# A change to a kernel

A Trainium2 kernel in raw Bass. Each change is traced through the code before it is run; then its result is given, and at the end why.

## The inputs

From the reference program:

~~~python
D_MODEL = 1024
BATCH = 1
SEQ = 256
DEPTH = 1
DEC_BATCH = 8
DEC_SEQ = 1
PAST_LEN = 1024
PAGE_SIZE = 128
CONV_WIDTH = D_MODEL // 4
CONV_K = 3
ATTN_HEAD_DIM = 64
ATTN_HEADS = (D_MODEL - CONV_WIDTH) // ATTN_HEAD_DIM
ATTN_WIDTH = ATTN_HEADS * ATTN_HEAD_DIM
D_MIX = CONV_WIDTH + ATTN_WIDTH
D_IN_PROJ = 3 * CONV_WIDTH + 3 * ATTN_WIDTH
DILATED_PATTERNS = ((128, 1), (512, 4), (2048, 16))
WINDOW_MAX = max(w for w, _ in DILATED_PATTERNS)
ATTN_SCALE = 1.0 / math.sqrt(ATTN_HEAD_DIM)
N_BUCKETS = 32
MAX_DISTANCE = WINDOW_MAX
MEM_TOKENS = 256
MEM_HEADS = 4
MEM_HEAD_DIM = D_MODEL // MEM_HEADS
MEM_WIDTH = MEM_HEADS * MEM_HEAD_DIM
MEM_SCALE = 1.0 / math.sqrt(MEM_HEAD_DIM)
N_EXPERTS = 32
TOP_K = 4
D_FF = D_MODEL
SWIGLU_LIMIT = 7.0
SWIGLU_ALPHA = 1.702
EXPERT_BLOCK = 128
LN_EPS = 1e-5
DEEPNORM_ALPHA = (2 * DEPTH) ** 0.25
DEEPNORM_BETA = (8 * DEPTH) ** -0.25
NEG_INF = -1e30
kernel_name = 'hymba_conv_dilated_attn_moe_decoder_step'
~~~

The reference program's inputs, by name, type and shape:

~~~text
x_prompt: float32 [1, 256, 1024]
x_sample: float32 [8, 1, 1024]
mem_prompt: float32 [1, 256, 1024]
cache_win_k: float32 [1, 8, 1024, 12, 64]
cache_win_v: float32 [1, 8, 1024, 12, 64]
state_conv: float32 [1, 8, 2, 256]
cache_mem_k: float32 [1, 8, 256, 4, 256]
cache_mem_v: float32 [1, 8, 256, 4, 256]
rel_bias_table: float32 [32, 12]
w_in: float32 [1, 1024, 3072]
w_conv: float32 [1, 3, 256]
w_out: float32 [1, 1024, 1024]
ln1_g: float32 [1, 1024]
ln1_b: float32 [1, 1024]
w_mem_q: float32 [1, 1024, 1024]
w_mem_k: float32 [1, 1024, 1024]
w_mem_v: float32 [1, 1024, 1024]
w_mem_o: float32 [1, 1024, 1024]
ln2_g: float32 [1, 1024]
ln2_b: float32 [1, 1024]
w_router: float32 [1, 1024, 32]
b_router: float32 [1, 32]
w_gate_up: float32 [1, 32, 1024, 2048]
b_gate_up: float32 [1, 32, 2048]
w_down: float32 [1, 32, 1024, 1024]
b_down: float32 [1, 32, 1024]
ln3_g: float32 [1, 1024]
ln3_b: float32 [1, 1024]
~~~

## The kernel

This version passes the check below. Parts that the changes do not touch are left out, as marked.

~~~python
import math
from contextlib import ExitStack
import numpy as np
import concourse.bass as bass
from concourse import mybir
F32 = mybir.dt.float32
BF16 = mybir.dt.bfloat16
F32R = mybir.dt.float32r
I32 = mybir.dt.int32
ALU = mybir.AluOpType
ACT = mybir.ActivationFunctionType
AX = mybir.AxisListType
P = 128
D = 1024
DC = D // P
NP_ = 256
NS = 8
T = NP_ + NS
TCH = [(0, P), (P, P), (2 * P, NS)]
CW = 256
H = 12
E = 64
AW = H * E
HP = H // 2
NPROJ = 3 * CW + 3 * AW
MH = 4
MT = 256
NX = 32
TOPK = 4
SLOTS = 64
# ... lines 31 to 37 left out
ROWB = (4, 0)
# ... lines 39 to 51 left out
    half = 16
# ... lines 53 to 63 left out
    parts["iota"] = np.tile(np.arange(1, SLOTS + 1), (P, 2))
    own = np.zeros((P, NS * H))
# ... lines 66 to 86 left out
    rows = lambda i: [("qb", i), ("wk", 2 * i), ("wk", 2 * i + 1)]
# ... lines 88 to 105 left out
def decoder_layer(nc, x_prompt, x_sample, mem_prompt, cache_win_k, cache_win_v, state_conv, cache_mem_k,
# ... lines 107 to 110 left out
    with ctx:
        def sem(name):
            return ctx.enter_context(nc.semaphore(name))
# ... lines 114 to 120 left out
        arena = ctx.enter_context(nc.sbuf_tensor("arena", [P, ARENA], F32))
# ... lines 122 to 125 left out
        nswi = ctx.enter_context(nc.sbuf_tensor("nswi", [1, 4], I32))
        ps = ctx.enter_context(nc.psum_tensor("ps", [P, 8, 512], F32))
        psf = ps[:, :, :].rearrange("p b n -> p (b n)")
# ... lines 129 to 137 left out
        def view(a, *dims):
            n = int(np.prod(dims))
            v = arena[:, a:a + n] if a < ARENA else late[:, a - ARENA:a - ARENA + n]
            if len(dims) == 2:
                return v.rearrange("p (a b) -> p a b", a=dims[0])
            if len(dims) == 3:
                return v.rearrange("p (a b c) -> p a b c", a=dims[0], b=dims[1])
            return v
        a_const = region(NCONST)
        cst = view(a_const, NCONST)
        def con(name):
            a, n = CONST_AT[name]
            return cst[:, a:a + n]
        ident = con("ident")
# ... lines 152 to 154 left out
        def tiny(n):
            a = cut[0]
            cut[0] += n
            assert cut[0] <= 700
            return small[:, a:a + n]
        a_xT = region(DC * T)
        xT = view(a_xT, DC, T)
        a_xh = region(3 * D)
        xh = view(a_xh, 3, D)
        a_bgu = region(2 * D)
        bgu3 = view(a_bgu, D).bitcast(BF16)
        xs3 = view(a_bgu + D, D // 2).bitcast(BF16)
# ... lines 167 to 209 left out
        gcol, bcol = ([par[:, 6 + DC * (2 * i + j):6 + DC * (2 * i + j) + DC] for i in range(2)] for j in range(2))
        par_rows = view(a_xh + D + 384, P)
        mx, nm, sm, rs = (tiny(4).rearrange("p (a b) -> p a b", a=2) for _ in range(4))
        ssm = tiny(8)
        stats = tiny(36).rearrange("p (t n) -> p t n", t=3)
        mv = tiny(6).rearrange("p (t n) -> p t n", t=3)
        rstd = tiny(6).rearrange("p (t n) -> p t n", t=3)
# ... lines 217 to 223 stand in the diff
        dself = tiny(H)
        pick_s = tiny(NS)
        mean_w = tiny(P)
        squares_s = tab8[:, 0:DC * NS].rearrange("p (c n) -> p c n", c=DC)
        sums_s = tab8[:, DC * NS:(DC + 2) * NS].rearrange("p (k n) -> p k n", k=2)
        part_s = xh[:, 2, :]
        x_s = xT[:, :, NP_:T]
        a_low = a_small + cut[0]
        tiny(P)
        beforeb, onesb = (arena[:, a_low + 64 * i:a_low + 64 * i + 64].bitcast(BF16) for i in range(2))
        one3 = tiny(NX)
        m0 = a_proj
        xTe = view(m0, DC, P)
# ... lines 237 to 240 left out
        actT = view(m0 + 3072, 4, P)
        yb = view(m0 + 3584, 2, 512)
        wr = view(m0 + 4608, DC, NX)
# ... lines 244 to 265 stand in the diff
        yo = view(a_tail, 3, D)
        landed = [sem(f"landed{s}") for s in range(RING)]
# ... lines 268 to 271 left out
        s_par = sem("s_par")
        s_late = sem("s_late")
# ... lines 274 to 276 left out
        s_kvst = sem("s_kvst")
# ... lines 278 to 294 left out
        s_bt = sem("s_bt")
        s_bt_out = sem("s_bt_out")
# ... lines 297 to 313 left out
        s_xs = sem("s_xs")
# ... lines 315 to 320 left out
        s_first = sem("s_first")
        s_yz = sem("s_yz")
# ... lines 323 to 325 left out
        s_sc = sem("s_sc")
# ... lines 327 to 352 left out
        s_sq = sem("s_sq")
        s_xh = sem("s_xh")
# ... lines 355 to 368 stand in the diff
        s_yo = sem("s_yo")
        s_g3d = sem("s_g3d")
        dve_own = sem("dve_own")
        e_sel = sem("e_sel")
        e_selg = sem("e_selg")
# ... lines 374 to 379 stand in the diff
        e_u2 = sem("e_u2")
        e_sig = sem("e_sig")
# ... lines 382 to 386 left out
        e_dn = sem("e_dn")
# ... lines 388 to 394 left out
        e_pos = sem("e_pos")
# ... lines 396 to 468 left out
        def by_unit(v):
            return v.rearrange("p (u s q) -> p u s q", u=DC // 2, s=2)
        def every_second(v):
            return v.rearrange("p (u q s) -> p u s q", u=DC // 2, s=2)
# ... lines 473 to 583 left out
        def _(pool):
# ... lines 585 to 589 left out
            nc.gpsimd.tensor_copy(tab8[0:NX + 1, :].rearrange("p (b h) -> p b h", b=NS),
                                  tab[0:NX + 1, :].unsqueeze(1).broadcast_to((NX + 1, NS, H))).then_inc(s_zero, 1)
            pool.dma_start(par_rows[0:6, :], w_conv[0].rearrange("k (c p) -> (k c) p", p=P)).then_inc(s_par, 16)
# ... lines 593 to 600 stand in the diff
            pool.wait_ge(s_bt_out, 1)
            pool.dma_start(scratch_bias, b_row[0:H, :].unsqueeze(1).broadcast_to((H, SHIFTS, 384))).then_inc(
# ... lines 603 to 644 left out
            pool.wait_ge(s_qscr, 32)
            for i in MEM_PAIRS:
# ... lines 647 to 660 stand in the diff
            nc.gpsimd.tensor_tensor(y1, y1, g3[:, 0, :], ALU.mult).then_inc(s_y1, 1)
            pool.wait_ge(s_y1, 1)
            nc.gpsimd.tensor_tensor(y1, y1, g3[:, 1, :], ALU.add).then_inc(s_y1, 1)
        @block.scalar
        def _(act):
# ... lines 666 to 732 left out
            def sample_exp(k, n, own_score):
# ... lines 734 to 736 left out
                if own_score:
                    nc.scalar.activation(es[0:n, 256:257], ssm[0:n, 0:1], ACT.Exp,
                                         bias=ssm[0:n, 2:3]).then_inc(s_sex, 1)
            def sample_av_out(k, width):
                for g in range(2):
                    act.wait_ge(s_sav, 2 * k + g + 1)
                    nc.scalar.copy(avs[:, g, 0:width], psf[:, 2048 + 1024 * g:2048 + 1024 * g + width]).then_inc(
                        s_sav_out, 1)
            def layer_norm(k):
# ... lines 746 to 756 stand in the diff
                    nc.scalar.activation(xT[:, c, 0:NP_], ps[:, 2 + c % 4, 0:NP_], ACT.Identity,
                                         bias=bcol[k][:, c:c + 1], scale=gcol[k][:, c:c + 1]).then_inc(s_lt_out, 1)
            def last_layer_norm():
                for i, t in enumerate(LORDER):
# ... lines 761 to 763 left out
                    if i == 0:
                        act.wait_ge(s_mr, 4 + 1)
                        nc.scalar.activation(yo[0:n, t, :], psf[0:n, 512 * LASTB[t]:512 * LASTB[t] + D],
                                             ACT.Identity, bias=mv[0:n, t, 1:2], scale=rstd[0:n, t, 1:2]).then_inc(
# ... lines 768 to 774 stand in the diff
                dense_out(n, mqT[:, n - 40, 0:NP_], NP_, 1.0 / 16)
            for h in range(H, H + MH + 2):
                if h < H + MH:
# ... lines 778 to 782 left out
                if h >= H + 2:
                    act.wait_ge(s_av, h - 1)
                    j = h - 2 - H
                    nc.scalar.copy(mixT[:, 2 * j:2 * j + 2, 0:NP_],
# ... lines 787 to 811 stand in the diff
                    nc.scalar.activation(sg_, g2, ACT.Sigmoid, scale=1.702).then_inc(e_sig, 1)
# ... lines 813 to 820 stand in the diff
                else:
                    nc.scalar.copy(yb, ps[:, 4:6, :]).then_inc(e_yb, 1)
            with act.Fori(0, pairs_but_one) as it:
# ... lines 824 to 827 left out
        def _(dve):
            own = [0]
            def link(ins):
                own[0] += 1
                ins.then_inc(dve_own, 1)
                dve.wait_ge(dve_own, own[0])
# ... lines 834 to 857 left out
            dve.wait_ge(s_bt, 1)
            nc.vector.tensor_copy(b_row[0:H, :], ps[0:H, 4, 0:384]).then_inc(s_bt_out, 1)
            nc.vector.tensor_copy(bsm, ps[:, 5, 0:2 * H].rearrange("p (c h) -> p c h", c=2)).then_inc(s_bt_out, 1)
# ... lines 861 to 866 stand in the diff
                nc.vector.tensor_copy(dst, psf[0:n, 512 * b:512 * b + width]).then_inc(s_nat_out, 1)
            def bias_rest(n, half, i):
# ... lines 869 to 891 left out
            link(nc.vector.tensor_tensor(pick_s, ident[:, 24:32], ident[:, 56:64], ALU.add))
            link(nc.vector.tensor_tensor(pick_s, pick_s, ident[:, 88:96], ALU.add))
# ... lines 894 to 900 stand in the diff
            nc.vector.tensor_copy(ur[:, :, 0:NS], u[:, :, NP_:T]).then_inc(s_conv, 1)
# ... lines 902 to 935 left out
            nc.vector.tensor_copy(beforeb, con("before")).then_inc(s_low, 1)
# ... lines 937 to 1008 left out
                    nc.vector.tensor_tensor(selfw[0:NS, 0:n], ps[0:NS, 6, 0:n], con("own")[0:NS, :],
                                            ALU.mult).then_inc(s_spT_out, 1)
# ... lines 1011 to 1046 left out
            def scale_of(k, i, t, shift):
# ... lines 1048 to 1050 left out
                if shift:
                    nc.vector.scalar_tensor_tensor(mv[0:n, t, 1:2], mv[0:n, t, 0:1], -1.0, rstd[0:n, t, 1:2],
                                                   ALU.mult, ALU.mult).then_inc(s_mr, 1)
            def layer_norm(k):
# ... lines 1055 to 1060 stand in the diff
                        nc.vector.tensor_copy(part_s[:, 512 * half:512 * half + 512], ps[:, 6 + half, :]).then_inc(
                            s_mqs_out, 1)
                for c in range(1, DC, 2):
                    dve.wait_ge(s_lt, DC * k + c + 1)
                    nc.vector.tensor_scalar(xT[:, c, 0:NP_], ps[:, 2 + c % 4, 0:NP_], gcol[k][:, c:c + 1],
                                            bcol[k][:, c:c + 1], ALU.mult, ALU.add).then_inc(s_lt_odd, 1)
            tokens = lambda v: v.unsqueeze(1).broadcast_to((P, DC, NS))
            channels = lambda v: v.unsqueeze(2).broadcast_to((P, DC, NS))
# ... lines 1069 to 1082 left out
            def sample_centred(k):
# ... lines 1084 to 1086 left out
                nc.vector.tensor_reduce(sums_s[:, 1, :], squares_s.rearrange("p c n -> p n c"), AX.X,
                                        ALU.add).then_inc(s_sx2, 1)
            def sample_variance(k):
                dve.wait_ge(s_sv, k + 1)
                nc.vector.tensor_scalar(sums_s[:, 0, :], ps[:, 6, 72:72 + NS], EPS, None, ALU.add).then_inc(s_sve, 1)
# ... lines 1092 to 1099 stand in the diff
                for i, t in enumerate(LORDER):
                    n = TCH[t][1]
# ... lines 1102 to 1136 left out
            residual(32, 7, 8)
            layer_norm(0)
# ... lines 1139 to 1144 stand in the diff
                b = h % 2
                dve.wait_ge(s_sc, h + 1)
                link(nc.vector.tensor_reduce(mx[:, b, :], ps[:, 4 + b, :].rearrange("p (c m) -> p c m", c=2), AX.X,
# ... lines 1148 to 1166 left out
            residual(48, 5, 7)
            sample_variance(1)
# ... lines 1169 to 1192 stand in the diff
            wide = lambda v: v.broadcast_to((P, 3, NX))
            own[0] += 2
            nc.vector.tensor_tensor(gtm, lgt, wide(top8[:, :, 3:4]), ALU.is_gt).then_inc(dve_own, 1)
# ... lines 1196 to 1198 left out
            for t in range(3):
                own[0] += 1
                nc.vector.tensor_tensor_scan(cum[:, t, :], con("ones")[:, 0:NX], eqm[:, t, :], left[:, t:t + 1],
# ... lines 1202 to 1270 stand in the diff
                dve.wait_ge(e_act, k + 1)
# ... lines 1272 to 1279 left out
            def add_scattered(n):
                dve.wait_ge(e_y_out, DC * n + 1)
                for c in range(DC):
                    dve.wait_ge(e_y, DC * n + (c + 1))
                    nc.vector.tensor_tensor(xT[:, c, :], xT[:, c, :], ps[:, 2 + c % 2, 0:T], ALU.add).then_inc(
                        e_y_out, 1)
# ... lines 1286 to 1293 stand in the diff
                nc.vector.tensor_copy(SelT[0:64, 1, :], ps[64:P, 3, 0:T]).then_inc(e_st_out, 1)
                nc.vector.tensor_copy(SelT[64:P, 1, :], ps[0:64, 3, 0:T]).then_inc(e_st_out, 1)
# ... lines 1296 to 1309 stand in the diff
        def _(pe):
            mm = nc.tensor.matmul
            tp = nc.tensor.transpose
# ... lines 1313 to 1319 left out
            for c in range(DC):
# ... lines 1321 to 1324 left out
                tp(ps[:, b, 0:P], x2[:, 0, cols], ident)
                tp(ps[:, b, P:2 * P], x2[:, 1, cols], ident)
# ... lines 1327 to 1333 stand in the diff
                        pe.wait_ge(s_mT_out, c - 3)
                    tp(ps[:, 4 + c % 4, 0:P], m2_[:, 0, P * c:P * c + P], ident)
                    tp(ps[:, 4 + c % 4, P:2 * P], m2_[:, 1, P * c:P * c + P], ident).then_inc(s_mT, 1)
            def small_turns():
# ... lines 1338 to 1343 left out
                for c in range(2):
                    mm(ps[:, 5, c * H:(c + 1) * H], oh[:, 384 + c * P:384 + (c + 1) * P], tb, start=True, stop=True)
                mm(ps[0:NS * H, 5, 32:33], tab8[0:NX + 1, :], oh[:, 640:641], start=True, stop=True)
                for c in range(2):
# ... lines 1348 to 1354 stand in the diff
            def dense_half(what, i, tiles, behind=None):
                arrived(pe, (what, i))
                w = quarters((what, i))
                count = len(tiles)
                n0 = TILE0[what] + count * (i // 2)
                for j in range(count):
                    n = n0 + j
                    if i % 2 == 0 and n >= 4:
                        pe.wait_ge(s_dn_out, n - 3)
                    out, lhs, rhs = tiles[j]
                    for k in range(4):
                        kk = 4 * (i % 2) + k
                        ins = mm(out(n), lhs(w, k, kk), rhs(w, k, kk), start=(kk == 0), stop=(kk == 7))
                    if i % 2:
                        ins.then_inc(s_dn, 1)
                    if i % 2 == 0 and j == count - 1:
                        ins.then_inc(s_half, 1)
                    if behind and j in behind:
                        behind[j]()
# ... lines 1374 to 1535 left out
            def sample_means(k):
                pe.wait_ge(s_mw, 1)
                pe.wait_ge(s_sx, k + 1)
                mm(ps[:, 6, 64:64 + NS], mean_w, sums_s[:, 0, :], start=True, stop=True).then_inc(s_sm, 1)
# ... lines 1540 to 1567 stand in the diff
                for i in range(4):
                    arrived(pe, ("wmq", i))
# ... lines 1570 to 1638 left out
                    ins.then_inc(s_av, 1)
            pe.wait_ge(s_av_out, H + MH)
# ... lines 1641 to 1677 stand in the diff
                    for t in range(2):
# ... lines 1679 to 1701 stand in the diff
                        w, x = bgu3[0:3 * NX, :], selE[0:3 * NX, a, :]
                    for gu in range(2):
                        for j in range(2):
                            ins = mm(ps[64 * j:64 * j + 64, 6 * a + gu, :], x,
                                     w[:, D * gu + 512 * j:D * gu + 512 * j + 512], start=(c < 0), stop=(c == 7),
                                     skip_group_check=True)
# ... lines 1708 to 1732 left out
            def down(r, k, behind=None):
                for i in range(4):
                    item_arrived(pe, r, ITEM_AT[k, 8 + i])
                    w = expert_slot(ITEM_AT[k, 8 + i]).rearrange("p (k n) -> p k n", k=2)
                    for kk in range(2):
                        m = 2 * i + kk
                        x = actT[:, m % 4, 64 * (m // 4):64 * (m // 4) + 64]
                        for j in range(2):
                            half = j if k % 2 == 0 else 1 - j
# ... lines 1742 to 1745 left out
                        behind()
            def scatter(it, c):
# ... lines 1748 to 1754 stand in the diff
                    pe.wait_ge(e_at_out, 2 * it + 1)
# ... lines 1756 to 1775 left out
            def pair(r, j, last=False):
                it = 2 * r + j
                pe.wait_ge(e_gx_out, it + 1)
                pe.wait_ge(e_sb, it + 1)
                pe.wait_ge(e_u2, 2 * it + 1)
                def sum_first():
                    pe.wait_ge(e_u2, 2 * it + 3)
                    for half in range(2):
                        sum_turned(0, half)
                gate_up(r, 2 * j, it)
                gate_up(r, 2 * j + 1, it, last)
                pe.wait_ge(e_at_out, 2 * it + 2)
                down(r, 2 * j, sum_first if last else None)
                pe.wait_ge(e_act, 2 * it + 3)
                turn_act()
                if not last:
                    pe.wait_ge(e_u2, 2 * it + 3)
                    pe.wait_ge(e_sel, it + 2)
                    gather()
                pe.wait_ge(e_at_out, 2 * it + 3)
                if last:
                    sum_turned(1, 0)
                down(r, 2 * j + 1)
# ... lines 1799 to 1834 left out
~~~

## The check

Each version is built for the chip and then run in the instruction-level simulator with its race detector on. The run must end, and the outputs must be finite and agree with the reference within bounds. A version can fail by a data race, a semaphore race, a deadlock, NaN or inf, wrong values, a read of memory that it has not written, or a refusal by the build. The simulator fills memory that was never written with NaN and refuses most reads of bytes that still belong to an earlier tile. The race detector takes semaphore waits and drains, with what follows from them, as order. Queue order serves between TensorE's matmuls and transposes, except in the row-tile case below; on another engine it does not order a compute instruction's write after an earlier compute instruction's read, whatever the distance. It also counts as data races, when nothing orders them, two engines on one PSUM bank and 32-partition quadrant, reads included; two matmuls from different row tiles of one tiling mode into one bank and quadrant; and two Pool instructions in which different Q7 cores both read or both write the same 16 partitions, the cores being counted from each operand's start partition. A wait on an engine's compute instruction covers its earlier compute instructions. Most reads of SBUF or PSUM bytes last written under another tensor's name are refused, padding included.

## Change 1, to the kernel above

~~~diff
--- before.py
+++ after.py
@@ -217,7 +217,8 @@
         tab = tiny(H)
         tab8 = tiny(NS * H)
         bsm = tiny(2 * H).rearrange("p (c h) -> p c h", c=2)
-        brc = tiny(1)
+        brow = tiny(NX)
+        gather_gb = tiny(2 * DC).rearrange("p (i c) -> p i c", i=2)
         bself = tiny(1)
         warm = tiny(2)
         sself = tiny(1)
@@ -244,22 +245,23 @@
         g3 = view(m0 + 4864, 2, D)
         m1 = m0 + 4864 + 2 * D
         assert m1 + 768 + 2 * T + 2 * SLOTS <= a_mix + DC * T
-        Sel = view(m1, 3 * SLOTS).bitcast(BF16).rearrange("p (t a s) -> p t a s", t=3, a=2)
+        Sel = view(m1, 2 * SLOTS).bitcast(BF16).rearrange("p (t a s) -> p t a s", t=2, a=2)
+        SelS = view(m1 + 192, 2, SLOTS)
         SelG = view(m1 + 384, 3, 2, SLOTS)
         SelT = view(m1 + 768, 2, T)
         selE = view(m1 + 768 + 2 * T, SLOTS).bitcast(BF16).rearrange("p (a s) -> p a s", a=2)
         x3 = view(a_xh, 3 * D).bitcast(BF16).rearrange("p (t k n) -> p t k n", t=2, k=3)
-        rest = view(m0 + 1024, 2, D)
-        rest_s = view(m0, D)
-        mid_s = view(a_bgu + D + D // 2, D // 2).bitcast(BF16)
+        xh2 = view(m0 + 1024, 2, D)
+        rest = view(m0, D)
+        xs_rows = view(a_bgu + D, D)
         m2 = a_vnat
         lgt, gtm, eqm, cum, posm, gat, rex = (view(m2 + 96 * i, 3, NX) for i in (0, 1, 2, 3, 5, 6, 7))
         msk = view(m2 + 384, 48).bitcast(BF16).rearrange("p (t e) -> p t e", t=3)
-        lgTs = view(m2 + 768, T)
+        minus = view(m2 + 1072, P // 2).bitcast(BF16)
         top8 = view(m2 + 768 + T, 3, 8)
         left, rsum = (view(m2 + 792 + T + 3 * i, 3) for i in range(2))
         cmax, over, lim4 = view(m2 + 798 + T, 1), view(m2 + 799 + T, 1), view(m2 + 800 + T, 4)
-        assert 804 + T <= 2 * AW
+        assert 804 + T <= 1072 and 1072 + P // 2 <= 2 * AW
         assert a_lg == a_memv + 2048
         extra = [view(a, 2048) for a in (a_memv, a_lg, a_memT, a_tail + D)]
         extra_whole = view(a_memv, 4096)
@@ -355,14 +357,18 @@
         s_lt = sem("s_lt")
         s_lt_out = sem("s_lt_out")
         s_lt_odd = sem("s_lt_odd")
-        s_x2 = sem("s_x2")
-        s_x1 = sem("s_x1")
-        s_xr = sem("s_xr")
-        s_x2b = sem("s_x2b")
-        s_x3 = sem("s_x3")
         s_xz = sem("s_xz")
+        s_xhs = sem("s_xhs")
+        s_srow = sem("s_srow")
+        s_srow_out = sem("s_srow_out")
+        s_rts = sem("s_rts")
         s_rt = sem("s_rt")
-        s_rt_out = sem("s_rt_out")
+        s_cnt = sem("s_cnt")
+        s_route = sem("s_route")
+        s_three = sem("s_three")
+        s_less = sem("s_less")
+        s_gatT_out = sem("s_gatT_out")
+        s_split = sem("s_split")
         s_gex = sem("s_gex")
         s_low = sem("s_low")
         s_nsw = sem("s_nsw")
@@ -374,6 +380,7 @@
         e_sb = sem("e_sb")
         e_gx = sem("e_gx")
         e_gx_out = sem("e_gx_out")
+        e_gx_odd = sem("e_gx_odd")
         e_wu = sem("e_wu")
         e_gu = sem("e_gu")
         e_g2 = sem("e_g2")
@@ -593,8 +600,7 @@
             for i, v in enumerate((ln1_g, ln1_b, ln2_g, ln2_b)):
                 pool.dma_start(par_rows[6 + DC * i:6 + DC * i + DC, :], v[0].rearrange("(c p) -> c p", p=P)).then_inc(
                     s_par, 16)
-            with nc.allow_non_contiguous_dma(reason="one router bias per row"):
-                pool.dma_start(brc[0:NX, :], b_router[0].rearrange("(e a) -> e a", a=1)).then_inc(s_par, 16)
+            pool.dma_start(brow, b_router.broadcast_to((P, NX))).then_inc(s_par, 16)
             for i in range(3):
                 pool.dma_start(bgu_f[NX * i:NX * i + NX, :], b_gate_up[0]).then_inc(s_bgu, 16)
             pool.dma_start(o_sconv[0, :, 0, :], state_conv[0, :, 1, :]).then_inc(s_stored, 16)
@@ -647,14 +653,25 @@
                 spread("mqb", scratch_mq, D, i, s_mq[i])
             pool.wait_ge(s_kvst, 96)
             pool.dma_start(wr, w_router[0].rearrange("(c p) e -> p c e", p=P)).then_inc(s_late, 16)
+            for tl in (lgt, posm):
+                nc.gpsimd.memset(tl, 0.0).then_inc(s_low, 1)
+            pool.wait_ge(s_sc, H + MH)
+            nc.gpsimd.memset(yb, 0.0).then_inc(s_yz, 1)
+            pool.wait_ge(s_yz, 1)
+            pool.dma_start(yb[0:NX], b_down[0].rearrange("e (h n) -> e h n", h=2)).then_inc(s_first, 16)
             pool.wait_ge(s_dn, 56)
             pool.dma_start(g3[:, 0, :], ln3_g.broadcast_to((P, D))).then_inc(s_g3, 16)
             pool.dma_start(g3[:, 1, :], ln3_b.broadcast_to((P, D))).then_inc(s_g3, 16)
-            pool.wait_ge(s_yz, 1)
-            pool.dma_start(yb[0:NX], b_down[0].rearrange("e (h n) -> e h n", h=2)).then_inc(s_first, 16)
-            for t in range(2):
-                pool.wait_ge(s_x2b, t + 1)
-                nc.gpsimd.tensor_tensor(x3[:, t, 2, :], rest[:, t, :], x3[:, t, 1, :], ALU.subtract).then_inc(s_x3, 1)
+            nc.gpsimd.memset(SelT, 0.0).then_inc(s_yz, 1)
+            hi0 = by_unit(x3[:, 0, 0, :])
+            pool.wait_ge(s_xh, 3)
+            nc.gpsimd.tensor_copy(hi0, every_second(xh2[:, 0, :])).then_inc(s_split, 1)
+            pool.wait_ge(s_split, 1)
+            nc.gpsimd.tensor_tensor(by_unit(rest), every_second(xh2[:, 0, :]), hi0, ALU.subtract).then_inc(s_split, 1)
+            pool.wait_ge(s_split, 2)
+            nc.gpsimd.tensor_copy(x3[:, 0, 1, :], rest).then_inc(s_split, 1)
+            pool.wait_ge(s_split, 3)
+            nc.gpsimd.tensor_tensor(x3[:, 0, 2, :], rest, x3[:, 0, 1, :], ALU.subtract).then_inc(s_split, 1)
             y1 = yo[:, LORDER[0], :]
             pool.wait_ge(s_g3, 32)
             pool.wait_ge(s_xh, 5)
@@ -746,11 +763,17 @@
                 nc.scalar.activation(warm[:, k:k + 1], con("ones")[:, 0:1], ACT.Sqrt)
                 act.wait_ge(s_sve, k + 1)
                 nc.scalar.activation(sums_s[:, 0, :], sums_s[:, 0, :], ACT.Sqrt).then_inc(s_svq, 1)
+                if k == 1:
+                    act.wait_ge(s_srow, 1)
+                    act.wait_ge(s_xz, 1)
+                    nc.scalar.copy(by_unit(xs_rows[0:NS, :]), every_second(psf[0:NS, 3072:3072 + D])).then_inc(
+                        s_srow_out, 1)
+                rows_of = (xh, xh2)[k]
                 for t in range(2):
                     act.wait_ge(s_var, 2 * k + t + 1)
                     nc.scalar.activation(rstd[:, t, 0:1], rstd[:, t, 0:1], ACT.Sqrt).then_inc(s_sq, 1)
                     act.wait_ge(s_mr, 2 * k + t + 1)
-                    nc.scalar.activation(xh[:, t, :], psf[:, 512 * ROWB[t]:512 * ROWB[t] + D], ACT.Identity,
+                    nc.scalar.activation(rows_of[:, t, :], psf[:, 512 * ROWB[t]:512 * ROWB[t] + D], ACT.Identity,
                                          bias=mv[:, t, 1:2], scale=rstd[:, t, 1:2]).then_inc(s_xh, 1)
                 for c in range(0, DC, 2):
                     act.wait_ge(s_lt, DC * k + c + 1)
@@ -768,7 +791,7 @@
                                                  s_xh, 1)
             sample_exp(0, NS * H, True)
             sample_av_out(0, AW)
-            act.wait_ge(s_bt_out, 5)
+            act.wait_ge(s_bt_out, 6)
             act.wait_ge(s_mst, 32)
             layer_norm(0)
             for n in range(40, 48):
@@ -787,25 +810,25 @@
                                    ps[:, 7, :].rearrange("p (c n) -> p c n", c=2)).then_inc(s_av_out, 1)
             sample_av_out(1, D)
             layer_norm(1)
-            for t, (_, n) in enumerate(TCH):
-                act.wait_ge(s_x2, t + 1)
-                b = (4, 6, 2)[t]
-                if t == 0:
-                    act.wait_ge(s_xz, 1)
-                nc.scalar.copy(by_unit(x3[:, t, 0, :] if t < 2 else xs3[0:n, :]),
-                               every_second(psf[0:n, 512 * b:512 * b + D])).then_inc(s_x1, 1)
-            for t, (_, n) in enumerate(TCH):
-                act.wait_ge(s_xr, t + 1)
-                nc.scalar.copy(x3[:, t, 1, :] if t < 2 else mid_s[0:n, :],
-                               rest[:, t, :] if t < 2 else rest_s[0:n, :]).then_inc(s_x2b, 1)
-            act.wait_ge(s_rt_out, 3)
+            rest1 = psf[:, 512 * ROWB[1]:512 * ROWB[1] + D]
+            nc.scalar.copy(by_unit(x3[:, 1, 0, :]), every_second(xh2[:, 1, :])).then_inc(s_three, 1)
+            act.wait_ge(s_less, 1)
+            nc.scalar.copy(x3[:, 1, 1, :], rest1).then_inc(s_three, 1)
+            act.wait_ge(s_less, 2)
+            nc.scalar.copy(x3[:, 1, 2, :], rest1).then_inc(s_three, 1)
+            act.wait_ge(s_route, 2)
             nc.scalar.activation(rex, rex, ACT.Exp).then_inc(s_gex, 1)
+            def x_scaled(n):
+                act.wait_ge(e_gx, n)
+                for c in range(4):
+                    ins = nc.scalar.activation(xTe[:, c, :], ps[:, 6, P * c:P * c + P], ACT.Identity,
+                                               bias=gather_gb[:, 1, c:c + 1], scale=gather_gb[:, 0, c:c + 1])
+                ins.then_inc(e_gx_out, 1)
             act.wait_ge(s_nsw, 4)
             act.sem_inc(e_yb, 1)
             act.sem_inc(e_at_out, 1)
             pairs_but_one = act.value_load(nswi[0:1, 3:4], min_val=15, max_val=79)
-            act.wait_ge(e_gx, 1)
-            nc.scalar.copy(xTe, ps[:, 6:8, :].rearrange("p b (c n) -> p (b c) n", n=P)).then_inc(e_gx_out, 1)
+            x_scaled(1)
             def pair(it, last=False):
                 for a in range(2):
                     act.wait_ge(e_g2, 2 * it + (a + 1))
@@ -813,8 +836,7 @@
                     act.wait_ge(e_at, 2 * it + (a + 2))
                     nc.scalar.copy(actT, ps[:, 2, :].rearrange("p (q n) -> p q n", q=4)).then_inc(e_at_out, 1)
                 if not last:
-                    act.wait_ge(e_gx, it + 2)
-                    nc.scalar.copy(xTe, ps[:, 6:8, :].rearrange("p b (c n) -> p (b c) n", n=P)).then_inc(e_gx_out, 1)
+                    x_scaled(2 * it + 3)
                 act.wait_ge(e_dn, 2 * it + 2)
                 if last:
                     nc.scalar.copy(yb[:, 0, :], ps[:, 4, :]).then_inc(e_yb, 1)
@@ -861,6 +883,8 @@
             nc.vector.tensor_copy(bself[0:NS * H, :], ps[0:NS * H, 5, 32:33]).then_inc(s_bt_out, 1)
             nc.vector.tensor_copy(stT, ps[:, 6, 0:32].rearrange("p (c n) -> p c n", c=2)).then_inc(s_bt_out, 1)
             nc.vector.tensor_copy(par, ps[:, 6, 32:32 + 6 + 4 * DC]).then_inc(s_bt_out, 1)
+            nc.vector.tensor_copy(gather_gb, ps[:, 6, 96:96 + 2 * DC].rearrange("p (i c) -> p i c", i=2)).then_inc(
+                s_bt_out, 1)
             def rows_out(k, dst, n, width):
                 b = NATB[k]
                 dve.wait_ge(s_nat, k + 1)
@@ -894,7 +918,7 @@
             nc.vector.tensor_tensor(pick_s, pick_s, ident[:, 120:128], ALU.add).then_inc(s_pick, 1)
             dve.wait_ge(s_dn_out, 6)
             dve.wait_ge(s_par, 16 * 6)
-            dve.wait_ge(s_bt_out, 5)
+            dve.wait_ge(s_bt_out, 6)
             u = proj[:, GC0:GC0 + 2, :]
             link(nc.vector.tensor_tensor(u, u, proj[:, HH0:HH0 + 2, :], ALU.mult))
             low_parts(12, 13)
@@ -1055,6 +1079,11 @@
                 stats_of(k, 0, 0, ROWB[0])
                 stats_of(k, 1, 1, ROWB[1], lambda: scale_of(k, 0, 0, True))
                 scale_of(k, 1, 1, True)
+                if k == 1:
+                    dve.wait_ge(s_low, 5)
+                    dve.wait_ge(s_rts, 1)
+                    link(nc.vector.tensor_tensor(lgt[0:NS, 2, :], ps[0:NS, 7, 2 * NX:3 * NX], brow[0:NS, :], ALU.add))
+                    link(nc.vector.max(top8[:, 2, :], lgt[:, 2, :]))
                 if k == 0:
                     dve.wait_ge(s_mqs, 1)
                     for half in range(2):
@@ -1092,8 +1121,9 @@
             def sample_scaled(k):
                 dve.wait_ge(s_svq, k + 1)
                 link(nc.vector.reciprocal(sums_s[:, 0, :], sums_s[:, 0, :]))
-                link(nc.vector.tensor_tensor(x_s, x_s, tokens(sums_s[:, 0, :]), ALU.mult))
-                link(nc.vector.tensor_tensor(x_s, x_s, channels(gcol[k]), ALU.mult))
+                nc.vector.tensor_tensor(squares_s, x_s, tokens(sums_s[:, 0, :]), ALU.mult).then_inc(s_xhs, 1)
+                dve.wait_ge(s_xhs, k + 1)
+                link(nc.vector.tensor_tensor(x_s, squares_s, channels(gcol[k]), ALU.mult))
                 nc.vector.tensor_tensor(x_s, x_s, channels(bcol[k]), ALU.add).then_inc(s_xs, 1)
             def last_layer_norm():
                 dve.wait_ge(s_g3, 32)
@@ -1139,6 +1169,8 @@
             dve.wait_ge(s_nat, 8)
             nc.vector.tensor_scalar(qs_nat[0:NS, :], psf[0:NS, 3072:3072 + D], 1.0 / 16, None, ALU.mult).then_inc(
                 s_nat_out, 1)
+            dve.wait_ge(s_kvst, 96)
+            nc.vector.tensor_scalar(minus, ident, -1.0, None, ALU.mult).then_inc(s_low, 1)
             for b in KEYS_IN_TURN[:KEYS_FIRST]:
                 key_scores(b)
             def mem_head_max(h):
@@ -1169,24 +1201,10 @@
             sample_scaled(1)
             residual(48, 7, 8)
             layer_norm(1)
-            dve.wait_ge(s_kvst, 96)
-            for tl in (lgt, posm, gat, SelT, yb):
-                ins = nc.vector.memset(tl, 0.0)
-                if tl is not yb:
-                    own[0] += 1
-                    ins.then_inc(dve_own, 1)
-            ins.then_inc(s_yz, 1)
-            dve.wait_ge(dve_own, own[0])
             dve.wait_ge(s_rt, 1)
-            nc.vector.tensor_scalar(lgTs[0:NX, :], ps[0:NX, 0, 0:T], brc[0:NX, :], None, ALU.add).then_inc(
-                s_rt_out, 1)
-            dve.wait_ge(s_rt, 2)
-            own[0] += 2
-            nc.vector.tensor_copy(lgt[:, 0:2, :], ps[:, 1, 0:2 * NX].rearrange("p (t e) -> p t e", t=2)).then_inc(
-                dve_own, 1)
-            nc.vector.tensor_copy(lgt[0:NS, 2, :], ps[0:NS, 1, 2 * NX:3 * NX]).then_inc(dve_own, 1)
-            dve.wait_ge(dve_own, own[0])
-            for t in range(3):
+            link(nc.vector.tensor_tensor(lgt[:, 0:2, :], ps[:, 6, 0:2 * NX].rearrange("p (t e) -> p t e", t=2),
+                                         brow.unsqueeze(1).broadcast_to((P, 2, NX)), ALU.add))
+            for t in range(2):
                 own[0] += 1
                 nc.vector.max(top8[:, t, :], lgt[:, t, :]).then_inc(dve_own, 1)
             dve.wait_ge(dve_own, own[0])
@@ -1202,69 +1220,64 @@
                                              ALU.mult, ALU.add).then_inc(dve_own, 1)
             dve.wait_ge(dve_own, own[0])
             link(nc.vector.scalar_tensor_tensor(cum, cum, float(TOPK), eqm, ALU.is_le, ALU.mult))
-            nc.vector.tensor_tensor(msk, cum, gtm, ALU.add).then_inc(s_rt_out, 1)
-            nc.vector.tensor_tensor(rex, lgt, wide(top8[:, :, 0:1]), ALU.subtract).then_inc(s_rt_out, 1)
-            def rest_of(t):
-                n = TCH[t][1]
-                b = (4, 6, 2)[t]
-                dve.wait_ge(s_x1, t + 1)
-                nc.vector.tensor_tensor(by_unit(rest[:, t, :] if t < 2 else rest_s[0:n, :]),
-                                        every_second(psf[0:n, 512 * b:512 * b + D]),
-                                        by_unit(x3[:, t, 0, :] if t < 2 else xs3[0:n, :]),
-                                        ALU.subtract).then_inc(s_xr, 1)
-            rest_of(0)
-            dve.wait_ge(s_rt_out, 2)
-            dve.wait_ge(s_rt, 3)
+            nc.vector.tensor_tensor(msk, cum, gtm, ALU.add).then_inc(s_route, 1)
+            nc.vector.tensor_tensor(rex, lgt, wide(top8[:, :, 0:1]), ALU.subtract).then_inc(s_route, 1)
+            dve.wait_ge(s_route, 1)
+            dve.wait_ge(s_cnt, 1)
             own[0] += 2
-            nc.vector.scalar_tensor_tensor(posm[:, 0:2, :], ps[:, 1, 128:192].rearrange("p (t e) -> p t e", t=2),
+            nc.vector.scalar_tensor_tensor(posm[:, 0:2, :], ps[:, 4, 0:2 * NX].rearrange("p (t e) -> p t e", t=2),
                                            1.0, msk[:, 0:2, :], ALU.add, ALU.mult).then_inc(dve_own, 1)
-            nc.vector.scalar_tensor_tensor(posm[0:NS, 2:3, :], ps[0:NS, 1, 192:224].unsqueeze(1), 1.0,
+            nc.vector.scalar_tensor_tensor(posm[0:NS, 2:3, :], ps[0:NS, 4, 2 * NX:3 * NX].unsqueeze(1), 1.0,
                                            msk[0:NS, 2:3, :], ALU.add, ALU.mult).then_inc(dve_own, 1)
             dve.wait_ge(dve_own, own[0])
-            for k in (1, 2):
-                own[0] += 1
-                nc.vector.tensor_copy(posm[32 * k:32 * k + NS, 2, :], posm[0:NS, 2, :]).then_inc(dve_own, 1)
-            dve.wait_ge(dve_own, own[0])
-            four = (P, 3, 2, SLOTS)
-            iota4 = con("iota").rearrange("p (a s) -> p a s", a=2).unsqueeze(1).broadcast_to(four)
+            four = (P, 2, 2, SLOTS)
+            iota = con("iota").rearrange("p (a s) -> p a s", a=2)
+            iota4 = iota.unsqueeze(1).broadcast_to(four)
+            few = (NS, 2, SLOTS)
             def select(q):
-                nc.vector.tensor_tensor(Sel, iota4, posm[:, :, bass.ds(q, 2)].unsqueeze(3).broadcast_to(four),
+                nc.vector.tensor_tensor(SelS[0:NS], iota[0:NS], posm[0:NS, 2, bass.ds(q, 2)].unsqueeze(2).broadcast_to(
+                    few), ALU.is_equal)
+                nc.vector.tensor_tensor(Sel, iota4, posm[:, 0:2, bass.ds(q, 2)].unsqueeze(3).broadcast_to(four),
                                         ALU.is_equal).then_inc(e_sel, 1)
             def pick_biases(q):
                 nc.vector.tensor_copy(selE[0:3 * NX], one3[0:3 * NX, bass.ds(q, 2)].unsqueeze(2).broadcast_to(
                     (3 * NX, 2, SLOTS))).then_inc(e_sb, 1)
             def advance(q, n):
                 dve.wait_ge(e_sel, n)
-                nc.vector.tensor_tensor(SelG, Sel, gat[:, :, bass.ds(q, 2)].unsqueeze(3).broadcast_to(four),
+                nc.vector.tensor_tensor(SelG[0:NS, 2], SelS[0:NS], gat[0:NS, 2, bass.ds(q, 2)].unsqueeze(
+                    2).broadcast_to(few), ALU.mult)
+                nc.vector.tensor_tensor(SelG[:, 0:2], Sel, gat[:, 0:2, bass.ds(q, 2)].unsqueeze(3).broadcast_to(four),
                                         ALU.mult).then_inc(e_selg, 1)
                 nc.vector.tensor_scalar(posm[:, :, bass.ds(q, 2)], posm[:, :, bass.ds(q, 2)], -float(SLOTS), None,
                                         ALU.add).then_inc(e_pos, 1)
+            def x_scaled(n):
+                dve.wait_ge(e_gx, n)
+                for c in range(4, DC):
+                    ins = nc.vector.tensor_scalar(xTe[:, c, :], ps[:, 7, P * (c - 4):P * (c - 4) + P],
+                                                  gather_gb[:, 0, c:c + 1], gather_gb[:, 1, c:c + 1], ALU.mult,
+                                                  ALU.add)
+                ins.then_inc(e_gx_odd, 1)
             select(0)
-            rest_of(1)
-            rest_of(2)
-            link(nc.vector.tensor_reduce(cmax[0:1, :], ps[0:1, 1, 224:256], AX.X, ALU.max))
+            pick_biases(0)
+            link(nc.vector.tensor_reduce(cmax[0:1, :], ps[0:1, 4, 96:96 + NX], AX.X, ALU.max))
             link(nc.vector.tensor_scalar(lim4[0:1, :], con("limit")[0:1, :], cmax[0:1, :], None, ALU.is_lt))
             link(nc.vector.tensor_reduce(over[0:1, :], lim4[0:1, :], AX.X, ALU.add))
             for i, (per, at0) in enumerate(((16.0, 16.0), (8.0, 8.0), (8.0, 7.0), (16.0, 15.0))):
                 nc.vector.tensor_scalar(nswi[0:1, i:i + 1], over[0:1, :], per, at0, ALU.mult, ALU.add).then_inc(
                     s_nsw, 1)
-            pick_biases(0)
-            dve.wait_ge(s_x2b, 3)
-            nc.vector.tensor_copy(xs3[32:32 + NS, :], mid_s[0:NS, :]).then_inc(s_x3, 1)
-            nc.vector.tensor_tensor(xs3[64:64 + NS, :], rest_s[0:NS, :], mid_s[0:NS, :], ALU.subtract).then_inc(
-                s_x3, 1)
+            x_scaled(2)
             dve.wait_ge(s_gex, 1)
             link(nc.vector.tensor_tensor(rex, rex, msk, ALU.mult))
             link(nc.vector.tensor_reduce(rsum, rex, AX.X, ALU.add))
             link(nc.vector.reciprocal(rsum, rsum))
-            nc.vector.tensor_tensor(gat, rex, wide(rsum.unsqueeze(2)), ALU.mult).then_inc(s_rt_out, 1)
-            dve.wait_ge(s_rt_out, 4)
+            nc.vector.tensor_tensor(gat, rex, wide(rsum.unsqueeze(2)), ALU.mult).then_inc(s_route, 1)
+            dve.wait_ge(s_route, 3)
             advance(0, 1)
-            dve.wait_ge(s_x2, 3)
             nc.vector.tensor_scalar(xT, xT, ALPHA, None, ALU.mult).then_inc(s_alpha, 1)
-            dve.wait_ge(s_rt, 4)
+            dve.wait_ge(s_cnt, 2)
+            dve.wait_ge(s_yz, 2)
             for half in range(2):
-                nc.vector.tensor_copy(SelT[0:NX, half, :], ps[0:NX, 3, 0:T]).then_inc(s_rt_out, 1)
+                nc.vector.tensor_copy(SelT[0:NX, half, :], ps[0:NX, 3, 0:T]).then_inc(s_gatT_out, 1)
             def clamp(k, b):
                 dve.wait_ge(e_gu, k + 1)
                 nc.vector.tensor_scalar(g2, ps[:, b, :], 7.0, None, ALU.min).then_inc(e_g2, 1)
@@ -1286,8 +1299,8 @@
             dve.wait_ge(s_alpha, 1)
             for first in (e_u2, e_st_out, e_act, e_y_out):
                 dve.sem_inc(first, 1)
-            pairs = dve.value_load(nswi[0:1, 0:1], min_val=16, max_val=80)
-            with dve.Fori(0, pairs) as it:
+            pairs_but_one = dve.value_load(nswi[0:1, 3:4], min_val=15, max_val=79)
+            def pair(it, last=False):
                 add_scattered(it)
                 dve.wait_ge(e_st, it + 1)
                 nc.vector.tensor_copy(SelT[:, 0, :], ps[:, 3, 0:T]).then_inc(e_st_out, 1)
@@ -1296,14 +1309,21 @@
                 clamp(2 * it, 0)
                 swiglu(2 * it)
                 q = ((it + 1) % 16) * 2
-                dve.wait_ge(e_pos, it + 1)
-                dve.wait_ge(e_selg, it + 1)
-                select(q)
-                advance(q, it + 2)
+                if not last:
+                    dve.wait_ge(e_pos, it + 1)
+                    dve.wait_ge(e_selg, it + 1)
+                    select(q)
+                    advance(q, it + 2)
                 clamp(2 * it + 1, 6)
-                pick_biases(q)
+                if not last:
+                    pick_biases(q)
                 swiglu(2 * it + 1)
-            dve.wait_ge(e_dn, 2 * pairs)
+                if not last:
+                    x_scaled(2 * it + 4)
+            with dve.Fori(0, pairs_but_one) as it:
+                pair(it)
+            pair(pairs_but_one, last=True)
+            dve.wait_ge(e_dn, 2 * pairs_but_one + 2)
             nc.vector.tensor_copy(yb[:, 1, :], ps[:, 5, :]).then_inc(s_yb_last, 1)
             last_layer_norm()
         @block.tensor
@@ -1327,7 +1347,7 @@
                 tp(ps[:, b, NP_:T], xh[0:NS, 2, cols], ident[0:NS, 0:NS]).then_inc(s_xT, 1)
             def turn_memory():
                 arrived(pe, ("mp", 0))
-                pe.wait_ge(s_bt_out, 5)
+                pe.wait_ge(s_bt_out, 6)
                 m2_ = halves(("mp", 0))
                 for c in range(DC):
                     if c >= 4:
@@ -1348,7 +1368,16 @@
                     tp(ps[:, 6, 16 * c:16 * c + 16], xh[0:2 * NS, 0, P * c:P * c + P], ident[0:2 * NS, 0:2 * NS])
                 pe.wait_ge(s_par, 16 * 6)
                 n_par = 6 + 4 * DC
-                tp(ps[:, 6, 32:32 + n_par], par_rows[0:n_par, :], ident[0:n_par, 0:n_par]).then_inc(s_bt, 1)
+                tp(ps[:, 6, 32:32 + n_par], par_rows[0:n_par, :], ident[0:n_par, 0:n_par])
+                every = par_rows[0:n_par, :].rearrange("p (q s) -> p s q", s=2)
+                for i in range(2):
+                    row = 6 + DC * (2 + i)
+                    to = ps[:, 6, 96 + DC * i:96 + DC * i + DC].rearrange("p (u s) -> p s u", s=2)
+                    for j in range(2):
+                        of_row = ident[0:n_par, row:row + DC].rearrange("p (u j) -> p j u", j=2)[:, j, :]
+                        for s in range(2):
+                            ins = mm(to[64 * j:64 * j + 64, s, :], every[:, s, :], of_row, start=True, stop=True)
+                ins.then_inc(s_bt, 1)
             def stay_awake(n, out):
                 for _ in range(n):
                     mm(out, ident, ident, start=True, stop=True)
@@ -1540,28 +1569,53 @@
             def sample_squares(k):
                 pe.wait_ge(s_sx2, k + 1)
                 mm(ps[:, 6, 72:72 + NS], mean_w, sums_s[:, 1, :], start=True, stop=True).then_inc(s_sv, 1)
-            def layer_norm(k, meanwhile=None):
+            def sample_rows():
+                pe.wait_ge(s_xhs, 2)
+                for c in range(DC):
+                    ins = tp(psf[0:NS, 3072 + P * c:3072 + P * c + P], squares_s[:, c, :], ident)
+                ins.then_inc(s_srow, 1)
+            def sample_logits():
+                pe.wait_ge(s_xs, 2)
+                pe.wait_ge(s_srow_out, 1)
+                pe.wait_ge(s_late, 16)
+                for c in range(DC):
+                    ins = mm(ps[0:NS, 7, 2 * NX:3 * NX], x_s[:, c, :], wr[:, c, :], start=(c == 0), stop=(c == DC - 1),
+                             skip_group_check=True)
+                ins.then_inc(s_rts, 1)
+                stay_awake(6, ps[:, 6, 0:P])
+            def logits_of(c):
+                for t in range(2):
+                    ins = mm(ps[:, 6, NX * t:NX * t + NX], xT[:, c, P * t:P * t + P], wr[:, c, :], start=(c == 0 and t == 0),
+                             stop=(c == DC - 1), skip_group_check=True)
+                return ins
+            def layer_norm(k, meanwhile):
                 pe.wait_ge(s_dn_out, 40 if k == 0 else 56)
                 for t in range(2):
                     b = ROWB[t]
                     for c in range(DC):
                         ins = tp(psf[:, 512 * b + P * c:512 * b + P * c + P], xT[:, c, P * t:P * t + P], ident)
                     ins.then_inc(s_ln, 1)
-                if meanwhile:
-                    meanwhile()
+                meanwhile()
+                rows_of = (xh, xh2)[k]
                 for t in range(2):
                     pe.wait_ge(s_xh, 2 * k + t + 1)
                     for c in range(4):
-                        ins = tp(ps[:, 2 + c, P * t:P * t + P], xh[:, t, P * c:P * c + P], ident)
+                        ins = tp(ps[:, 2 + c, P * t:P * t + P], rows_of[:, t, P * c:P * c + P], ident)
                         if t == 1:
                             ins.then_inc(s_lt, 1)
                 for c in range(4, DC):
                     pe.wait_ge(s_lt_odd if c % 2 else s_lt_out, 4 * k + (c - 4) // 2 + 1)
                     for t in range(2):
-                        ins = tp(ps[:, 2 + c % 4, P * t:P * t + P], xh[:, t, P * c:P * c + P], ident)
+                        ins = tp(ps[:, 2 + c % 4, P * t:P * t + P], rows_of[:, t, P * c:P * c + P], ident)
                     ins.then_inc(s_lt, 1)
-                pe.wait_ge(s_lt_out, 4 * k + 4)
-                pe.wait_ge(s_lt_odd, 4 * k + 4)
+                    if k == 1:
+                        logits_of(c - 4)
+                for c in range(4, DC):
+                    pe.wait_ge(s_lt_odd if c % 2 else s_lt_out, 4 * k + c // 2 + 1)
+                    if k == 1:
+                        ins = logits_of(c)
+                if k == 1:
+                    ins.then_inc(s_rt, 1)
             def sample_queries():
                 pe.wait_ge(s_xs, 1)
                 pe.wait_ge(s_svq, 1)
@@ -1641,37 +1695,35 @@
             dense_half("wmo", 1, out_columns, {0: lambda: sample_values(1, MH, "mv", D),
                                                3: lambda: sample_values_turned(1, D)})
             dense_half("wmo", 2, out_columns, {1: lambda: sample_dense(1, "wmo"), 3: lambda: sample_columns(1)})
-            dense_half("wmo", 3, out_columns, {0: lambda: sample_means(1), 2: lambda: sample_squares(1)})
-            layer_norm(1)
-            pe.wait_ge(s_xs, 2)
-            pe.wait_ge(s_late, 16)
-            for c in range(DC):
-                ins = mm(ps[0:NX, 0, 0:T], wr[:, c, :], xT[:, c, :], start=(c == 0), stop=(c == 7))
-            ins.then_inc(s_rt, 1)
-            def x2_rows(t):
-                (t0, n), b = TCH[t], (4, 6, 2)[t]
-                for c in range(DC):
-                    ins = tp(psf[0:n, 512 * b + P * c:512 * b + P * c + P], xT[:, c, t0:t0 + n], ident)
-                ins.then_inc(s_x2, 1)
-            x2_rows(0)
-            pe.wait_ge(s_rt_out, 1)
-            for t, (t0, n) in enumerate(TCH):
-                ins = tp(ps[0:n, 1, NX * t:NX * t + NX], lgTs[0:NX, t0:t0 + n], ident[0:NX, 0:NX])
-            ins.then_inc(s_rt, 1)
-            x2_rows(1)
-            x2_rows(2)
-            stay_awake(8, ps[:, 0, 384:512])
-            pe.wait_ge(s_rt_out, 2)
-            pe.wait_ge(s_low, 2)
+            dense_half("wmo", 3, out_columns, {0: lambda: sample_means(1), 1: lambda: sample_squares(1),
+                                               2: sample_rows})
+            layer_norm(1, sample_logits)
+            rest1 = [ps[:, ROWB[1] + j, :] for j in range(2)]
+            pe.wait_ge(s_low, 5)
+            for j in range(2):
+                rows = every_second(xh2[:, 1, :])[:, 2 * j:2 * j + 2]
+                mm(rest1[j], ident, rows, start=True, stop=False, skip_group_check=True)
+            pe.wait_ge(s_three, 1)
+            for j in range(2):
+                ins = mm(rest1[j], minus, x3[:, 1, 0, 512 * j:512 * j + 512], start=False, stop=True,
+                         skip_group_check=True)
+            ins.then_inc(s_less, 1)
+            pe.wait_ge(s_route, 1)
+            pe.wait_ge(s_low, 5)
             for t, (t0, n) in enumerate(TCH):
                 for c in range(t + 1):
                     m = TCH[c][1]
                     w = (beforeb if c == t else onesb)[0:m, 0:n]
-                    mm(ps[0:n, 1, 128 + NX * t:128 + NX * t + NX], w, msk[0:m, c, :], start=(c == 0), stop=(c == t))
+                    mm(ps[0:n, 4, NX * t:NX * t + NX], w, msk[0:m, c, :], start=(c == 0), stop=(c == t))
             for c in range(3):
                 m = TCH[c][1]
-                ins = mm(ps[0:1, 1, 224:256], onesb[0:m, 0:1], msk[0:m, c, :], start=(c == 0), stop=(c == 2))
-            ins.then_inc(s_rt, 1)
+                ins = mm(ps[0:1, 4, 96:96 + NX], onesb[0:m, 0:1], msk[0:m, c, :], start=(c == 0), stop=(c == 2))
+            ins.then_inc(s_cnt, 1)
+            pe.wait_ge(s_three, 2)
+            for j in range(2):
+                ins = mm(rest1[j], minus, x3[:, 1, 1, 512 * j:512 * j + 512], start=False, stop=True,
+                         skip_group_check=True)
+            ins.then_inc(s_less, 1)
             def gather():
                 for c in range(DC):
                     out = ps[:, 6 + c // 4, P * (c % 4):P * (c % 4) + P]
@@ -1679,23 +1731,26 @@
                         for k in range(3):
                             mm(out, x3[:, t, k, P * c:P * c + P], Sel[:, t].rearrange("p a s -> p (a s)"),
                                start=(t == 0 and k == 0), stop=False)
-                    ins = mm(out, xs3[0:64 + NS, P * c:P * c + P], Sel[0:64 + NS, 2].rearrange("p a s -> p (a s)"),
+                    ins = mm(out, xs_rows[0:NS, P * c:P * c + P], SelS[0:NS].rearrange("p a s -> p (a s)"),
                              start=False, stop=True)
-                ins.then_inc(e_gx, 1)
-            pe.wait_ge(s_xr, 3)
-            pe.wait_ge(s_x3, 4)
+                    if c % 4 == 3:
+                        ins.then_inc(e_gx, 1)
+            pe.wait_ge(s_split, 4)
+            pe.wait_ge(s_three, 3)
             pe.wait_ge(e_sel, 1)
             gather()
-            pe.wait_ge(s_rt_out, 4)
+            pe.wait_ge(s_route, 3)
             for t, (t0, n) in enumerate(TCH):
                 ins = tp(ps[0:NX, 3, t0:t0 + n], gat[0:n, t, :], ident[0:n, 0:n])
-            ins.then_inc(s_rt, 1)
+            ins.then_inc(s_cnt, 1)
             pe.wait_ge(s_nsw, 4)
             def gate_up(r, k, it, last=False):
                 a = k % 2
                 for c in range(-1, 8):
                     if c >= 0:
                         m = ITEM_AT[k, c]
+                        if a == 0 and c == 4:
+                            pe.wait_ge(e_gx_odd, it + 1)
                         item_arrived(pe, r, m)
                         w, x = expert_slot(m), xTe[:, c, SLOTS * a:SLOTS * a + SLOTS]
                     else:
@@ -1748,7 +1803,7 @@
                 half = c // 4
                 if c == 0:
                     pe.wait_ge(s_first, 16)
-                    pe.wait_ge(s_rt_out, 6)
+                    pe.wait_ge(s_gatT_out, 2)
                     pe.wait_ge(s_alpha, 1)
                     pe.wait_ge(e_yb, it + 1)
                     pe.wait_ge(e_st_out, 3 * it + 1)
~~~

### Trace

1. Hunks in order.
- tiny: `brc` becomes `brow` (NX) and `gather_gb` (2×DC).
- Views: Sel loses its third block, SelS (fp32), xh2, xs_rows and minus are new, rest is redefined, and the m2 assert is split.
- Semaphores: s_x2, s_x1, s_xr, s_x2b, s_x3 and s_rt_out go; s_xhs, s_srow, s_srow_out, s_rts, s_cnt, s_route, s_three, s_less, s_gatT_out, s_split and e_gx_odd come.
- Pool: brow DMA, memsets of lgt, posm, yb and SelT, and the split of token block 0.
- ACT: sample rows, xh2, the split of block 1, half of xTe.
- DVE: gather_gb, sample logits, minus, routing, the other half of xTe, a peeled last pair.
- PE: gather_gb matmuls (bank 6), sample_rows (6, 7), logits (6, 7), rest1 (0, 1), counts (4), gather (6, 7).

2. gather_gb. `every[:, s, :]` is [38, 64] and `of_row` is [38, 4], so out[64j+q, s, u] = par_rows[row+2u+j, 2q+s], feature 256u+2(64j+q)+s. In `every_second`, chunk 2u+s at position p holds 256u+2p+s. The two agree. Rows 22 and 30 are ln2_g and ln2_b, and the last row used is 37 of 38. Columns 96..111 lie clear of 32..69. s_bt now rides the last matmul and s_bt_out counts 6; ACT, DVE and `turn_memory` wait for 6, so par_rows inside xh[:, 1] is not overwritten early. s_par is still 6×16.

3. Space. m2: lim4 ends at 804+264 = 1068 ≤ 1072, and minus ends at 1136 ≤ 1536. Sel is 128 words, SelS occupies 192..319, and SelG starts at 384. xh2 fills m0+1024..3071 and actT starts at 3072. The tiny total grows by 47 under an assert of 700; the visible cuts come to about 560 and some are left out, so the total cannot be formed.

4. Do the earlier Pool memsets hit live bytes? lgt and posm follow `s_qscr, 32` and `s_kvst, 96`. The query scratch follows DVE's copy after `s_nat, 8`, and PE finishes in program order. yb follows `s_sc, H + MH`, all score matmuls; the exact old tenant of those bytes is in omitted lines. SelT overlaps the mixed columns and follows `s_dn, 56`, the last wmo tile. yb's DMA waits s_yz 1, and DVE waits s_yz 2 before writing SelT. s_low is 2 before, plus 2 Pool and 1 minus: 5, and the printed waits all want 5.

5. Does the reshuffled wmo item 3 deadlock? Tiles n = 52..55 signal s_dn 53..56 before each `behind`. At j=1 `sample_squares` needs the centred samples, which need means from j=0; residuals preceding `residual(48, 5, 7)` need at most n=52. At j=2 `sample_rows` needs s_xhs 2, hence s_svq 2, s_sve 2, s_sv 2 and residuals through n=54, already signalled. `residual(48, 7, 8)` comes after sample_scaled, so n=55 is not needed yet. No cycle appears. s_xz's producer is left out.

6. squares_s. DVE overwrites it after `dve.wait_ge(s_sv, k + 1)`, which follows s_sx2 through PE, so the reduction's read is ordered. The next multiply waits s_xhs k+1, which also closes the x_s read against the x_s write.

7. Banks 6 and 7 in layer_norm(1). ACT copies sample rows after s_srow; PE waits s_srow_out before logits in bank 7 and stay_awake in bank 6. DVE reads bank 7 after s_rts. Prompt logits: c=0, t=0 starts and clears the bank's bits; t=1 finds its columns clear and overwrites, which the Trainium skill's PSUM page gives as the disjoint-columns idiom. For c=4 the wait is s_lt_out 5 (chunk 0), for c=5 s_lt_odd 5 (chunk 1); the second loop waits 7, 7, 8, 8 for chunks 4..7. Each logits_of reads a finished chunk.

8. Token split. Block 1: PE starts rest1 in banks 0 and 1 after s_xh 4, adds minus×hi after s_three 1, and signals s_less 1; ACT copies mid, s_three 2; PE subtracts mid, s_less 2; ACT copies low, s_three 3. The bits stay set because no start touches those banks between, so each addition accumulates; ACT and PE alternate. Counts use bank 4 after chunk 6 was evacuated. Block 0 on Pool has a wait between each pair. Gather waits s_split 4 and s_three 3. bf16 products followed by an fp32 one share a group; gate_up already mixes bgu3 with other weights.

9. Is xTe safe over rest? Pool's last read of rest precedes s_split 4, which PE waits before gather, and e_gx gates both writers. ACT waits e_gx 1, 3, 5… (c=3, bank 6) and DVE 2, 4, 6… (c=7, bank 7). PE waits e_gx_out it+1 before gate_up and e_gx_odd it+1 at a=0, c=4, before the a=1 half writes banks 6 and 7. A middle trip it=7: ACT 17, DVE 18, after eight earlier gathers (16). These match. Empty slots receive the bias rather than zero, but SelG is zero there.

10. Routing. s_route: msk 1, rex 2, gat 3; ACT's exp waits 2, posm waits 1, SelT waits s_cnt 2. gat is now written whole, so its removed memset is not missed. posm and lgt sample padding comes from Pool. xT's ALPHA scaling lost s_x2, but its PE readers ended by s_rts and s_rt, both awaited by DVE.

11. Select and advance in the loop: e_sel and e_selg sit on the second instruction and so cover SelS and SelG[0:NS, 2]. Rewriting SelS after gather is ordered through e_gu in `clamp(2 * it, 0)`. The PE transpose of SelG is in omitted lines; the T-wide output fits reads of 0:n.

12. Last pair: DVE loads nswi[3] after s_alpha, which covers its write. With 15 loop trips, select runs for pairs 1..15 besides pair 0, and PE skips gather when last. The end wait is 2·15+2 = 32 = e_dn for 16 pairs.

13. No fault follows from the printed lines. Riskiest is the early memset of yb in the projection region, closed by `pool.wait_ge(s_sc, H + MH)`; next is xTe over rest, closed by `pe.wait_ge(s_split, 4)`. Unseen users of those regions and the tiny total leave some doubt. The forecast is a pass.

Verdict before the run: it passes the check (chance of passing: 75 in 100).

### Result

The version passed the check. It also gave the right result on a Trainium2 chip.

## Why change 1 passed

A near version failed with a data race:

~~~text
PsumBankConflict: PSUM bank conflict (core 0): PE WRITE(ps) and the earlier DVE READ(ps) both use PSUM bank 6, partitions 0-31, and nothing orders them: the earlier instruction is DVE instruction #484 and engine PE is only synchronized with DVE instructions through #483.
Prior Instruction I-2000 : DVE TensorTensor wait:S[s_rts]>=1 out=[dt.float32@late_set+64:[[8704, 8], [1, 32]]] in=[dt.float32@ps_set+3136:[[4096, 8], [1, 32]], dt.float32@arena_set+1547:[[19886, 8], [1, 32]]] op=AluOpType.add  update:S[dve_own]++1
[cut]
~~~

From that version to this one:

~~~diff
--- before.py
+++ after.py
@@ -1083,5 +1083,5 @@
                     dve.wait_ge(s_low, 5)
                     dve.wait_ge(s_rts, 1)
-                    link(nc.vector.tensor_tensor(lgt[0:NS, 2, :], ps[0:NS, 6, 2 * NX:3 * NX], brow[0:NS, :], ALU.add))
+                    link(nc.vector.tensor_tensor(lgt[0:NS, 2, :], ps[0:NS, 7, 2 * NX:3 * NX], brow[0:NS, :], ALU.add))
                     link(nc.vector.max(top8[:, 2, :], lgt[:, 2, :]))
                 if k == 0:
@@ -1580,11 +1580,11 @@
                 pe.wait_ge(s_late, 16)
                 for c in range(DC):
-                    ins = mm(ps[0:NS, 6, 2 * NX:3 * NX], x_s[:, c, :], wr[:, c, :], start=(c == 0), stop=(c == DC - 1),
+                    ins = mm(ps[0:NS, 7, 2 * NX:3 * NX], x_s[:, c, :], wr[:, c, :], start=(c == 0), stop=(c == DC - 1),
                              skip_group_check=True)
                 ins.then_inc(s_rts, 1)
-                stay_awake(6, ps[:, 7, 0:P])
+                stay_awake(6, ps[:, 6, 0:P])
             def logits_of(c):
                 for t in range(2):
-                    ins = mm(ps[:, 6, NX * t:NX * t + NX], xT[:, c, P * t:P * t + P], wr[:, c, :], start=(c == 0),
+                    ins = mm(ps[:, 6, NX * t:NX * t + NX], xT[:, c, P * t:P * t + P], wr[:, c, :], start=(c == 0 and t == 0),
                              stop=(c == DC - 1), skip_group_check=True)
                 return ins
~~~

The place most easily broken is the DVE read of the sample logits, which runs while PE moves on to the prompt logits. In the near version that read, instruction #484 (`wait:S[s_rts]>=1`), was in PSUM bank 6, where `logits_of` also writes.

The cut message does not name the PE instruction; likely it is in `logits_of(0)`. Between `s_rts` and it PE waits only for `s_xh` 3 and 4 and `s_lt_out` 5, all of which ACT raises. PE's knowledge of DVE then ends at #483, likely the last `scale_of`, through `s_mr` and `s_xh`. The first `s_lt_odd` wait of that layer norm, for c=5, comes after `logits_of(0)`.

Here the sample logits sit in `ps[0:NS, 7, 2 * NX:3 * NX]`. PE's next write to bank 7 is `gather()`, after `s_route` and `e_sel`, both raised by DVE after that read. The moved `stay_awake` into bank 6 follows `s_srow_out` and `s_xs` 2, so earlier readers have finished. The rule, in the check and on the skill's PSUM page, is that two engines need order per bank and quadrant.

The near diff also changes `start=(c == 0)` to `start=(c == 0 and t == 0)`. By the skill page, t=1's start would clear the bits of t=0's columns and its c=0 product would be overwritten. That fault's values were not run on their own.

The trace in hindsight. The forecast was right. Step 7 came closest: it placed the sample logits in bank 7 and the prompt logits in bank 6, and it settled the single start flag by the disjoint-columns idiom. A gap remains: step 7 ordered the DVE read after its writer (`s_rts`) but never asked which PE write to that bank comes next, and step 13 named `yb` and `xTe` as the riskiest instead. Steps 3, 4, 5 and 11 leaned on left-out lines: the tiny total, the old tenant of `yb`, the residuals, the SelG transpose. The pass settles the build space and finds no race or deadlock there in the simulator.

To carry over. When a small result shares PSUM with a later accumulation, check per bank and quadrant that TensorE waits for that read before its next write there; a wait on another engine covers it only if the read's completion follows, directly or through other engines, from what that engine had waited for before it signalled. With two groups interleaved in one bank and quadrant, check too that no matmul of theirs but the first issued there carries the start flag.
